# A change to a kernel

A Trainium2 kernel in raw Bass. Each change is traced through the code before it is run; then its result is given, and at the end why.

## The inputs

From the reference program:

~~~python
D_MODEL = 1024
BATCH = 1
SEQ = 256
DEPTH = 2
PLE_DIM = 256
N_EVEN = (DEPTH + 1) // 2
N_ODD = DEPTH // 2
D_FF = 2816
NORM_EPS = 1e-6
LN_EPS = 1e-5
GM_CHUNK = 128
GM_HEADS = 8
GM_HEAD_DIM = 128
GM_WIDTH = GM_HEADS * GM_HEAD_DIM
SSD_HEAD_DIM = 64
SSD_HEADS = 16
SSD_INNER = SSD_HEADS * SSD_HEAD_DIM
SSD_GROUPS = 2
SSD_STATE = 128
SSD_CONV = 4
SSD_CHUNK = 128
SSD_CONV_CH = SSD_INNER + 2 * SSD_GROUPS * SSD_STATE
HYB_IN = 2 * GM_WIDTH + SSD_INNER + SSD_CONV_CH + SSD_HEADS
HYB_OUT = GM_WIDTH + SSD_INNER
MLA_HEADS = 16
MLA_NOPE = 128
MLA_ROPE = 64
MLA_V = 128
MLA_Q_LORA = 256
MLA_KV_LORA = 128
MLA_QK = MLA_NOPE + MLA_ROPE
MLA_IN = MLA_Q_LORA + MLA_KV_LORA + MLA_ROPE
ROPE_BASE = 10000.0
ATTN_BLOCK = 128
kernel_name = "hybrid_gmlp_ssd_mla_macaron"
~~~

The reference program's inputs, by name, type and shape:

~~~text
x: float32 [1, 256, 1024]
p: float32 [2, 1, 256, 256]
positions: int32 [1, 256]
ffn1_pre_g: float32 [2, 1024]
ffn1_w_in: float32 [2, 1024, 5632]
ffn1_w_down: float32 [2, 2816, 1024]
ffn1_post_g: float32 [2, 1024]
mix_pre_g: float32 [2, 1024]
mix_post_g: float32 [2, 1024]
ffn2_pre_g: float32 [2, 1024]
ffn2_w_in: float32 [2, 1024, 5632]
ffn2_w_down: float32 [2, 2816, 1024]
ffn2_post_g: float32 [2, 1024]
ple_pre_g: float32 [2, 1024]
ple_w_gate: float32 [2, 1024, 1024]
ple_w_proj: float32 [2, 256, 1024]
ple_post_g: float32 [2, 1024]
hyb_w_in: float32 [1, 1024, 4624]
gm_ln_g: float32 [1, 1024]
gm_ln_b: float32 [1, 1024]
gm_w_s: float32 [1, 8, 128, 128]
gm_b_s: float32 [1, 8, 128]
ssd_conv_w: float32 [1, 4, 1536]
ssd_conv_b: float32 [1, 1536]
ssd_dt_bias: float32 [1, 16]
ssd_a_log: float32 [1, 16]
ssd_d: float32 [1, 16]
ssd_norm_g: float32 [1, 1024]
hyb_w_out: float32 [1, 2048, 1024]
mla_w_in: float32 [1, 1024, 448]
mla_q_norm_g: float32 [1, 256]
mla_kv_norm_g: float32 [1, 128]
mla_w_uq: float32 [1, 256, 3072]
mla_w_ukv: float32 [1, 128, 4096]
mla_w_out: float32 [1, 2048, 1024]
~~~

## The kernel

This version passes the check below. Parts that the changes do not touch are left out, as marked.

~~~python
from contextlib import ExitStack
import numpy as np
import concourse.bass as bass
from concourse import mybir
D = 1024
SEQ = 256
P = 128
D_FF = 2816
PLE = 256
BANK = 512
UNIT = 2048
RING = 5
KT = D // P
EPS = 1e-6
# ... lines 15 to 20 left out
HEADS = 16
NOPE, ROPE, VD = 128, 64, 128
Q_LORA, KV_LORA = 256, 128
# ... lines 24 to 28 left out
def hybrid_trunk(nc, stages, a, out):
# ... lines 30 to 39 left out
    with ctx:
        base = 16512
        at = [base]
        def place(name, shape, dt=f32, offset=None):
            size = int(np.prod(shape[1:])) * (2 if dt == bf16 else 4)
            if offset is None:
                offset = at[0]
                at[0] += (size + 31) // 32 * 32
            return nc.alloc_sbuf_tensor_at(name, shape, dt, offset=offset)
# ... lines 49 to 54 left out
        c_at = at[0]
# ... lines 56 to 63 left out
        ident = place("ident", [P, P])
# ... lines 65 to 68 left out
        cosT = place("cosT", [P, 2, ROPE // 2])
        sinT = place("sinT", [P, 2, ROPE // 2])
# ... lines 71 to 89 left out
        PS = ctx.enter_context(nc.psum_tensor("PS", [P, 8, BANK], f32))
        A, B, C, T = 0, 1, 2, 3
# ... lines 92 to 94 left out
        def sem(name):
            if name not in sems:
                sems[name] = ctx.enter_context(nc.semaphore(name))
            return sems[name]
# ... lines 99 to 105 left out
        def link(eng, name, ins):
            chains[name] += 1
            ins.then_inc(sem(name), 1)
            eng.wait_ge(sem(name), chains[name])
# ... lines 110 to 115 left out
        def split_hi(act, n):
# ... lines 117 to 119 left out
            act.activation(WH[:, n % RING, :], raw[:, n % RING, :], ACT.Copy).then_inc(sem("w_hi"), 1)
        def split_lo(dve, n):
# ... lines 122 to 124 left out
            dve.tensor_tensor(WL[:, n % RING, :], raw[:, n % RING, :], WH[:, n % RING, :],
                              ALU.subtract).then_inc(sem("w_lo"), 1)
        def splitter(eng, split):
            done = [0]
            def split_to(n):
                while done[0] <= n:
                    split(eng, done[0])
                    done[0] += 1
# ... lines 133 to 139 left out
        def tok(t):
            return slice(t * P, (t + 1) * P)
# ... lines 142 to 152 left out
        def wide(pe, n, t, bank, xh, xl, kt, start, stop, done=None, middle=None):
# ... lines 154 to 167 left out
        def col(s, t, what):
            c = (2 * s + t) * 8 + what
            return stat[:, c:c + 1]
        SQ, RS = 0, 1
# ... lines 172 to 183 left out
        def post_square(act, s, t):
# ... lines 185 to 187 left out
            for b in range(2):
# ... lines 189 to 194 left out
                elif stages[s][0] == "mla":
                    act.wait_ge(sem("ml_sq"), 2)
                else:
                    act.wait_ge(sem("pre_sq"), 2 * s + 2)
                act.activation(junk[:, half(b)], src, ACT.Square, scale=1.0 / 32 / post_factor(s),
                               accum_out=col(s, t, POST_SQ + b)).then_inc(sem("post_sq"), 1)
# ... lines 201 to 205 left out
        def pre_square(act, s, t):
            h_ready(act, s, t)
            if t:
                act.wait_ge(sem("pre_sq"), 2 * s + 1)
                if stages[s][0] == "mla":
                    act.wait_ge(sem("ml_sq"), 1)
# ... lines 212 to 215 left out
        def inverse_rms(pool, s, t):
            pool.wait_ge(sem("pre_sq"), 2 * s + t + 1)
            link(pool, "pool_chain", pool.tensor_scalar(col(s, t, RS), col(s, t, SQ), 1.0, EPS, ALU.mult, ALU.add))
            if stages[s][0] == "ffn":
                link(pool, "pool_chain", pool.tensor_scalar(col(s, t, POST_EPS), col(s, t, RS),
                                                            EPS / post_factor(s) ** 2, None, ALU.mult))
            pool.tensor_tensor(col(s, t, RS), col(s, t, RS), nhalf[:, 0:1], ALU.pow).then_inc(sem("pre_rs"), 1)
# ... lines 223 to 241 left out
        def update_h(dve, s, t, b):
            dve.wait_ge(sem("post_y"), 4 * s + 2 * t + b + 1)
            dve.scalar_tensor_tensor(h[:, t, half(b)], hn[:, t, half(b)], col(s, t, POST_RS), h[:, t, half(b)],
                                     ALU.mult, ALU.add).then_inc(sem("h_new"), 1)
# ... lines 246 to 285 left out
        def x_high(act, s, t, halves=(0, 1)):
            for a_ in halves:
                act.wait_ge(sem("x_tr"), 4 * s + 2 * t + a_ + 1)
                act.activation(x_half(XH, t, a_), x_psum(s, t, a_), ACT.Copy).then_inc(sem("x_hi"), 1)
# ... lines 290 to 294 left out
        def first_x_high(act, t, a_):
# ... lines 296 to 298 left out
            for q in range(4):
                kt = 4 * a_ + q
                ins = act.activation(XH[:, kt, tok(t)], PS[:, x_bank(0, t, a_), q * P:(q + 1) * P], ACT.Copy,
                                     scale=qg_cols[:, kt:kt + 1])
# ... lines 303 to 310 left out
        def load_table(act, func):
            act.activation(mark[:, 4:5], nhalf[:, 0:1], func)
# ... lines 313 to 329 left out
        def first_part_hi(act, n, part):
            act.wait_ge(sem(f"w_part{2 * n + part}"), 16)
            act.activation(unit_part(WH, n, part), unit_part(raw, n, part), ACT.Copy).then_inc(sem("w_part_hi"), 1)
# ... lines 333 to 500 left out
        def ffn_mult(dve, f, n):
            for t in range(2):
                ffn_product_done(dve, "up", f, t, n)
                dve.wait_ge(sem("silu"), 2 * f + t + 1)
                dve.tensor_tensor(act_h[:, t, :], PS[:, (C, A)[t], :], sg[:, t, :], ALU.mult).then_inc(sem("acted"), 1)
# ... lines 506 to 509 left out
        def ffn_high(act, f):
            act.wait_ge(sem("h_tr"), f + 1)
            act.activation(h_tile(HH), h_bank(), ACT.Copy).then_inc(sem("h_hi"), 1)
        def ffn_low(dve, f):
            dve.wait_ge(sem("h_hi"), f + 1)
            dve.tensor_tensor(h_tile(HL), h_bank(), h_tile(HH), ALU.subtract).then_inc(sem("h_lo"), 1)
        def rs_row_act(act, f):
            act.wait_ge(sem("rs_tr"), f + 1)
            act.activation(rs_row[:, :], PS[:, 6, 0:SEQ], ACT.Copy).then_inc(sem("rs_there"), 1)
# ... lines 519 to 536 left out
        def block_high(act, f, v):
            act.wait_ge(sem("b_act"), block_count(f, v))
            act.activation(BH[:, v % SLOTS, :], actb[:, v % 2, :], ACT.Copy).then_inc(sem("b_hi"), 1)
# ... lines 540 to 543 left out
        def ffn_act(act, s, done, split_to):
# ... lines 545 to 561 left out
            for p in range(8):
# ... lines 563 to 572 left out
                if p == 6 and s + 1 < NS and stages[s + 1][0] == "ple":
                    act.wait_ge(sem("p_loaded"), 16 * (stages[s + 1][1] + 1))
                    act.activation(p_hi[:, :, :], p_raw[:, :, :], ACT.Copy).then_inc(sem("p_hi"), 1)
# ... lines 576 to 641 left out
        def ple_sigmoid(act, s, t, b):
# ... lines 643 to 648 left out
            act.activation(gsb[:, t, half(b)], PS[:, n, :], ACT.Sigmoid, scale=col(s, t, RS)).then_inc(sem("ple_sig"), 1)
# ... lines 650 to 699 left out
        CW, CB, BS = smc(0, 48), smc(48, 12), smc(60, 8)
# ... lines 701 to 726 left out
        def hyb_pe(pe, s):
# ... lines 728 to 810 left out
            def transpose_out(src, t, done):
                for q in range(8):
                    ins = pe.transpose(PS[:, CT + q // 4, (q % 4) * P:(q % 4 + 1) * P],
                                       src[:, t, q * P:(q + 1) * P], ident[:, :])
                ins.then_inc(sem(done), 1)
            def out_unit(j, t):
                if j == 0:
                    pe.wait_ge(sem("hy_mixv"), t + 1)
                    pe.wait_ge(sem("hy_yalo"), t + 1)
                if j == 4:
                    pe.wait_ge(sem("hy_ylo"), t + 1)
                wide(pe, u + 18 + j, t, 4 + 2 * t, CH, CL, 2 * j, j == 0, j == 7, "out_done" if j == 7 else None,
                     middle=next_x(pe, s) if (j, t) == (7, 1) else None)
# ... lines 824 to 831 left out
            for kt in range(KT):
                ins = product(pe, PS[0:HEADS, P1, 0:SEQ], dt_hi[:, kt, :], dt_lo[:, kt, :], XH[:, kt, :], XL[:, kt, :],
# ... lines 834 to 837 left out
            for t in range(2):
                ins = pe.transpose(PS[:, P1, t * HEADS:(t + 1) * HEADS], dtT[:, tok(t)], ident[0:HEADS, 0:HEADS])
# ... lines 840 to 844 left out
            pe.matmul(PS[:, C, 0:32], tri[:, :], DA, start=True, stop=True)
            pe.matmul(PS[:, C, 32:48], tri[:, P - 1:P].broadcast_to([P, P]), DA[:, 0:HEADS], start=True, stop=True)\
# ... lines 847 to 855 left out
            for g in range(2):
                pe.transpose(PS[:, C, g * P:(g + 1) * P], cx[:, 8 + g, 3:3 + P], ident[:, :])
# ... lines 858 to 881 left out
            out_unit(0, 0)
            diagonal(0, 1)
            transpose_ya(1)
            out_unit(1, 0)
            out_unit(0, 1)
            cumulated(1, 0)
            out_unit(1, 1)
            cumulated(1, 1)
            out_unit(2, 0)
# ... lines 891 to 901 left out
            out_unit(2, 1)
            transpose_y(0)
            out_unit(3, 0)
            out_unit(3, 1)
            transpose_y(1)
            for j, t in lagged(range(4, 8)):
                out_unit(j, t)
        def hyb_act(act, s, done, split_to):
            u = first[s]
            def evacuate(idx):
                act.wait_ge(sem("w_used"), u + 2 * idx + 2)
                if idx in XBC:
                    if idx:
                        act.wait_ge(sem("hy_trx"), idx)
                    dst, f = xt[:, :, :], ACT.Copy
                elif idx in Z:
                    dst, f = zs[:, :, (idx - 3) * BANK:(idx - 2) * BANK], ACT.Silu
                elif idx in V:
                    dst, f = vt[:, :, (idx - 5) * BANK:(idx - 4) * BANK], ACT.Gelu_apprx_tanh
                else:
                    if idx == 8:
                        act.wait_ge(sem("hy_trx"), 3)
                    dst, f = ug[:, idx - 7, :, :], ACT.Gelu_apprx_tanh
                if idx == 0:
                    act.wait_ge(sem("pre_rs"), 2 * s + 2)
                for t in range(2):
                    ins = act.activation(dst[:, t, :], PS[:, PAIR[idx] + t, :], f, scale=col(s, t, RS))
                ins.then_inc(sem("hy_ev"), 1)
            def first_tap(j):
# ... lines 931 to 935 left out
                for q in range(4):
                    c = 4 * j + q
                    ins = act.activation(ca[:, q, :], cx[:, c, 0:SEQ], ACT.Identity, bias=CB[:, c:c + 1],
                                         scale=CW[:, 4 * c:4 * c + 1])
# ... lines 940 to 943 left out
            def decay(n):
                act.wait_ge(sem("hy_seg"), n + 1)
                act.activation(Eg[:, n % 2, :, :], Eg[:, n % 2, :, :], ACT.Exp).then_inc(sem("hy_exp"), 1)
            def copy_xs(t):
                act.wait_ge(sem("hy_back"), t + 1)
                act.activation(xs[:, t, :], flat_pair(CT), ACT.Copy).then_inc(sem("hy_xs"), 1)
            def out_high(t, base, tr, hi):
                act.wait_ge(sem(tr), t + 1)
                act.activation(CH[:, base:base + 8, tok(t)],
                               pair(CT).rearrange("p a (k n) -> p (a k) n", n=P), ACT.Copy).then_inc(sem(hi), 1)
            split_to(u + 3)
            act.wait_ge(sem("hy_dtw"), 16)
            act.activation(dt_hi[:, :, :], dt_w[:, :, :], ACT.Copy).then_inc(sem("hy_dth"), 1)
            act.wait_ge(sem("hy_small"), 32)
            act.activation(NEGA, ALOG, ACT.Exp).then_inc(sem("hy_al"), 1)
# ... lines 959 to 975 left out
            act.activation(EX, NA, ACT.Exp).then_inc(sem("hy_ex"), 1)
# ... lines 977 to 983 left out
            act.activation(DTE, DTE, ACT.Exp)
            act.activation(EA, ACS[:, HEADS:2 * HEADS], ACT.Exp).then_inc(sem("hy_dte"), 1)
# ... lines 986 to 994 left out
            act.activation(Btok[:, :], PS[:, C, 0:2 * P], ACT.Copy).then_inc(sem("hy_bt"), 1)
# ... lines 996 to 1017 left out
            act.activation(stT[:, :, :], pair(CT), ACT.Copy).then_inc(sem("hy_stv"), 1)
# ... lines 1019 to 1023 left out
        def hyb_dve(dve, s, done, split_to):
            u = first[s]
            def chain(ins):
                link(dve, "dve_chain", ins)
# ... lines 1028 to 1031 left out
            def taps(j, which):
# ... lines 1033 to 1036 left out
                for tap in which:
                    for q in range(4):
                        c = 4 * j + q
                        ins = dve.scalar_tensor_tensor(ca[:, q, :], cx[:, c, tap:tap + SEQ], CW[:, 4 * c + tap:4 * c + tap + 1],
                                                       ca[:, q, :], ALU.mult, ALU.add)
# ... lines 1042 to 1045 left out
            def segment(t, g):
# ... lines 1047 to 1052 left out
                c = t * HEADS + g * GH
                chain(dve.tensor_tensor(Eg[:, g, :, :], flat_pair(CT).rearrange("p (h l) -> p h l", h=GH),
                                        per_head(ACS[:, c:c + GH], GH, P), ALU.subtract))
                dve.tensor_scalar(Eg[:, g, :, :], Eg[:, g, :, :], 0.0, None, ALU.min).then_inc(sem("hy_seg"), 1)
            def weigh(t, g):
                n = 2 * t + g
                dve.wait_ge(sem("hy_exp"), n + 1)
                dve.tensor_tensor(Eg[:, g, :, :], Eg[:, g, :, :],
                                  cbm[:, n, :].unsqueeze(1).broadcast_to([P, GH, P]), ALU.mult)\
                   .then_inc(sem("hy_G"), 1)
            def times_dt(t):
                dve.wait_ge(sem("hy_xs"), t + 1)
                dve.tensor_tensor(heads(xd[:, t, :]), heads(flat_pair(CT)),
                                  per_head(DT[:, t * HEADS:(t + 1) * HEADS], HEADS, 64), ALU.mult)\
# ... lines 1067 to 1074 left out
            def normalise(c):
                dve.wait_ge(sem("hy_mv"), c + 1)
                dve.wait_ge(sem("hy_rv"), c + 1)
                for r in range(8):
                    v = vt[:, c, r * P:(r + 1) * P]
                    ins = dve.tensor_scalar(v, v, MV[:, 2 * r:2 * r + 1], RV[:, r:r + 1], ALU.subtract, ALU.mult)
                ins.then_inc(sem("hy_vn"), 1)
                dve.wait_ge(sem("hy_vn"), c + 1)
            def gate_v(c):
                dve.wait_ge(sem("hy_mix"), c + 1)
                b = (P1, P2)[c]
                dve.tensor_tensor(heads(vt[:, c, :], 8), heads(flat_pair(b), 8), per_head(BS, 8, P), ALU.add)\
# ... lines 1087 to 1091 left out
            def out_low(t, base, hi, lo):
                dve.wait_ge(sem(hi), t + 1)
                dve.tensor_tensor(CL[:, base:base + 8, tok(t)], pair(CT).rearrange("p a (k n) -> p (a k) n", n=P),
                                  CH[:, base:base + 8, tok(t)], ALU.subtract).then_inc(sem(lo), 1)
            def gated(t):
                dve.wait_ge(sem("hy_yd"), 2 * t + 2)
                dve.wait_ge(sem("hy_skip"), t + 1)
                dve.tensor_tensor(xs[:, t, :], flat_pair(P0), xs[:, t, :], ALU.add).then_inc(sem("hy_y"), 1)
                if t:
                    dve.wait_ge(sem("hy_y"), 3)
                    chain(dve.tensor_tensor(xs[:, t, :], xs[:, t, :], yo[:, :], ALU.add))
# ... lines 1103 to 1107 left out
            dve.tensor_tensor(dt_lo[:, :, :], dt_w[:, :, :], dt_hi[:, :, :], ALU.subtract).then_inc(sem("hy_dtl"), 1)
# ... lines 1109 to 1119 left out
            dve.tensor_copy(dtT[:, :], PS[0:HEADS, P1, 0:SEQ]).then_inc(sem("hy_dtc"), 1)
# ... lines 1121 to 1125 left out
            for t in range(2):
                hs = slice(t * HEADS, (t + 1) * HEADS)
                ins = dve.scalar_tensor_tensor(X0[:, hs], PS[:, P1, hs], col(s, t, RS), DTB, ALU.mult, ALU.add)
# ... lines 1129 to 1133 left out
            chain(dve.tensor_scalar(S1, EX, 2.0, None, ALU.add))
# ... lines 1135 to 1139 left out
            for c in terms[7:0:-1]:
                chain(dve.scalar_tensor_tensor(PO, PO, c, S2, ALU.add, ALU.mult))
            chain(dve.scalar_tensor_tensor(PO, PO, terms[0], S1, ALU.add, ALU.mult))
            chain(dve.scalar_tensor_tensor(DT, X0, 0.0, PO, ALU.max, ALU.add))
            dve.wait_ge(sem("hy_al"), 1)
            dve.scalar_tensor_tensor(DA.rearrange("p (t h) -> p t h", t=2), DT.rearrange("p (t h) -> p t h", t=2), -1.0,
                                     NEGA.unsqueeze(1).broadcast_to([P, 2, HEADS]), ALU.mult, ALU.mult)\
# ... lines 1147 to 1150 left out
            dve.tensor_copy(ACS, PS[:, C, 0:48]).then_inc(sem("hy_acv"), 1)
            dve.wait_ge(sem("hy_acv"), 1)
            dve.tensor_tensor(DTE, ACS[:, 32:48], ACS[:, 0:HEADS], ALU.subtract).then_inc(sem("hy_dea"), 1)
# ... lines 1154 to 1158 left out
            dve.tensor_tensor(heads(xde[:, :]), heads(xd[:, 0, :]), per_head(DTE, HEADS, 64), ALU.mult)
# ... lines 1160 to 1166 left out
            dve.tensor_tensor(cbm[:, :, :], PS[:, T, :].rearrange("p (n l) -> p n l", l=P),
                              tri[:, :].unsqueeze(1).broadcast_to([P, 4, P]), ALU.mult).then_inc(sem("hy_cbm"), 1)
# ... lines 1169 to 1200 left out
            dve.tensor_tensor(heads(yo[:, :]), heads(flat_pair(CT)), per_head(EA, HEADS, 64), ALU.mult)\
# ... lines 1202 to 1210 left out
        def hyb_early(pool):
# ... lines 1212 to 1216 left out
            pool.tensor_tensor(wsT[:, :, :], wsT[:, :, :], tri[:, :].unsqueeze(1).broadcast_to([P, 8, P]), ALU.mult)\
                .then_inc(sem("hy_wsm"), 1)
        def hyb_pool(pool, s):
# ... lines 1220 to 1224 left out
            for t in range(2):
                pool.wait_ge(sem("hy_xs"), t + 1)
                pool.tensor_tensor(heads(xs[:, t, :]), heads(xs[:, t, :]), per_head(DV, HEADS, 64), ALU.mult)\
                    .then_inc(sem("hy_skip"), 1)
            for c in range(2):
# ... lines 1230 to 1232 left out
                link(pool, "pool_chain", pool.tensor_scalar(RV, MV.rearrange("p (h q) -> p h q", q=2)[:, :, 1], LN_EPS, None,
                                                            ALU.add))
# ... lines 1235 to 1238 left out
                link(pool, "pool_chain", pool.tensor_tensor(vt[:, c, :], vt[:, c, :], gm_g[:, :], ALU.mult))
                pool.tensor_tensor(vt[:, c, :], vt[:, c, :], gm_b[:, :], ALU.add).then_inc(sem("hy_v"), 1)
            pool.wait_ge(sem("w_used"), first[s] + 18)
            pool.dma_start(ng[:, :], a["ssd_g"].partition_broadcast(P)).then_inc(sem("hy_ng"), 16)
            for t in range(2):
                pool.wait_ge(sem("hy_ysq"), 2 * t + 2)
                ms, rs = GQ[:, 2 * t:2 * t + 2], GQ[:, 4 + 2 * t:6 + 2 * t]
                link(pool, "pool_chain", pool.tensor_scalar(rs, ms, 1.0 / 512, EPS, ALU.mult, ALU.add))
                pool.tensor_tensor(rs, rs, nhalf[:, 0:2], ALU.pow).then_inc(sem("hy_yrs"), 1)
        HALF = ROPE // 2
        kT = place("kT", [P, HEADS, SEQ], offset=x_at)
        o = s_at
        qT = place("qT", [P, HEADS, SEQ], offset=o); o += 16384
        vv = place("vv", [P, 2, HEADS * VD], offset=o); o += 16384
        qrT = place("qrT", [P, 8, SEQ], offset=o); o += 8192
        krT = place("krT", [P, 2, SEQ], offset=o); o += 2048
# ... lines 1255 to 1260 left out
        cn = place("cn", [P, 2, BANK], offset=c_at)
        cTH = place("cTH", [P, 3, SEQ], f32r, offset=c_at + 4096)
        cTL = place("cTL", [P, 3, SEQ], f32r, offset=c_at + 4096 + 3072)
        cg = place("cg", [P, Q_LORA + KV_LORA], offset=c_at + 10240)
        ra = place("ra", [P, HEADS, HALF], offset=c_at + 12288)
# ... lines 1266 to 1284 stand in the diff
            return PS[:, lo:lo + 2, :]
        def piece_emptied(pe, n):
            for m in range(n - 1, -1, -1):
                if PIECES[m][0] == PIECES[n][0]:
# ... lines 1289 to 1291 left out
        def piece_ready(eng, s, n):
            if PIECES[n][2] is None:
                eng.wait_ge(sem("ml_X"), sum(PIECES[i][2] is None for i in range(n + 1)))
            else:
                eng.wait_ge(sem("w_used"), first[s] + PIECES[n][2] + 1)
        def piece_filled(ins, n):
            ins.then_inc(sem("ml_X" if PIECES[n][2] is None else "w_used"), 1)
        def mla_pe(pe, s):
# ... lines 1300 to 1308 stand in the diff
                split_done(pe, u + j)
                wh = whole(WH, u + j).rearrange("p (k n) -> p k n", k=4)
# ... lines 1311 to 1317 stand in the diff
                    kt = 4 * j + q
                    ins = product(pe, PS[:, 2 * t, 0:448], XH[:, kt, tok(t)], XL[:, kt, tok(t)],
                                  wh[:, q, 0:448], wl[:, q, 0:448], kt == 0, kt == KT - 1)
                if t == 1:
                    ins.then_inc(sem("w_used"), 1)
                elif j == 1:
# ... lines 1324 to 1330 stand in the diff
                for c in range(2):
                    for q in range(2):
                        ins = product(pe, PS[:, PIECES[n][0][c], :], cTH[:, q, tok(t)], cTL[:, q, tok(t)],
                                      wh[:, q, c * BANK:(c + 1) * BANK], wl[:, q, c * BANK:(c + 1) * BANK],
                                      q == 0, q == 1)
                piece_filled(ins, n)
# ... lines 1337 to 1342 stand in the diff
                    ins = product(pe, PS[:, PIECES[n][0][c], :], cTH[:, 2, tok(t)], cTL[:, 2, tok(t)],
                                  whole(WH, u + 3)[:, cols], whole(WL, u + 3)[:, cols], True, True)
                piece_filled(ins, n)
            def turned(n, unit, kts, h0, base):
                piece_emptied(pe, n)
                split_done(pe, unit)
                wh = whole(WH, unit).rearrange("p (k n) -> p k n", k=kts)
                wl = whole(WL, unit).rearrange("p (k n) -> p k n", k=kts)
                for r in range(4):
                    out_ap = PS[:, PIECES[n][0][r // 2], (r % 2) * SEQ:(r % 2 + 1) * SEQ]
                    w = slice((h0 + r) * P, (h0 + r + 1) * P)
                    for q in range(kts):
                        ins = product(pe, out_ap, wh[:, q, w], wl[:, q, w], cTH[:, base + q, :], cTL[:, base + q, :],
                                      q == 0, q == kts - 1)
                piece_filled(ins, n)
# ... lines 1358 to 1363 stand in the diff
                        ins = pe.transpose(PS[:, PIECES[n][0][r // 2], (r % 2) * SEQ + t * P:(r % 2) * SEQ + (t + 1) * P],
                                           qr[:, t, w:w + P], ident[:, :])
                piece_filled(ins, n)
            rope_queries(0)
            values(0, 0)
            transpose_latents(1)
            values(0, 1)
# ... lines 1371 to 1383 stand in the diff
                for t in range(2):
                    n = (t + 1) * P
                    dst = PS[:, hd % 2, t * P:t * P + n]
                    pe.matmul(dst, qT[:, hd, tok(t)], kT[:, hd, 0:n], start=True, stop=False)
                    ins = pe.matmul(dst, qrT[:, hd // 2, tok(t)], krT[:, hd % 2, 0:n], start=False, stop=True)
                ins.then_inc(sem("ml_S"), 1)
            def transpose_probabilities(hd):
# ... lines 1391 to 1393 left out
                for q in range(3):
                    ins = pe.transpose(PS[:, C, q * P:(q + 1) * P], pr[:, hd % 2, q * P:(q + 1) * P], ident[:, :])
                ins.then_inc(sem("ml_PT"), 1)
            def weighted_values(hd):
                pe.wait_ge(sem("ml_PTe"), hd + 1)
                if hd % 2 == 0 and hd:
                    pe.wait_ge(sem("ml_Olo"), hd // 2)
                lo = (hd % 2) * SEQ
                w = slice(hd * VD, (hd + 1) * VD)
                pe.matmul(PS[:, T, lo:lo + SEQ], vv[:, 0, w], pT[:, hd % 2, 0:SEQ], start=True, stop=False)
                ins = pe.matmul(PS[:, T, lo + P:lo + SEQ], vv[:, 1, w], pT[:, hd % 2, SEQ:3 * P], start=False, stop=True)
                ins.then_inc(sem("ml_O"), 1)
            def out_unit(j, t):
                pe.wait_ge(sem("ml_Olo"), j + 1)
                wide(pe, u + 7 + j, t, 4 + 2 * t, CH, CL, 2 * j, j == 0, j == 7, "out_done" if j == 7 else None,
                     middle=next_x(pe, s) if (j, t) == (7, 1) else None)
# ... lines 1410 to 1438 stand in the diff
        def empty(n, op):
            def four(tile, h0):
                return tile[:, h0:h0 + 4, :].rearrange("p (a h) n -> p a (h n)", a=2)
# ... lines 1442 to 1451 stand in the diff
        def mla_act(act, s, done, split_to):
            u = first[s]
            split_to(u + 3)
            def latent_squares(t):
# ... lines 1456 to 1459 left out
                act.wait_ge(sem("pre_rs"), 2 * s + t + 1)
                act.wait_ge(sem("pre_sq"), 2 * s + t + 1)
                act.activation(junk[:, 0:Q_LORA], PS[:, 2 * t, 0:Q_LORA], ACT.Square, scale=col(s, t, RS),
# ... lines 1463 to 1468 stand in the diff
                   .then_inc(sem("ml_chi"), 1)
# ... lines 1470 to 1475 stand in the diff
            pre_square(act, s, 1)
            split_to(u + 4)
            latents_high(0)
            latent_squares(1)
            split_to(u + 5)
            take(V00)
            latents_high(1)
            take(V01)
# ... lines 1484 to 1498 stand in the diff
                    p = pr[:, hd % 2, t * P:t * P + (t + 1) * P]
                    c = 2 * hd + t
                    ins = act.activation(p, p, ACT.Exp, bias=NMX[:, c:c + 1], scale=SCALE, accum_out=SUM[:, c:c + 1])
                ins.then_inc(sem("ml_exp"), 1)
            def copy_pT(hd):
                act.wait_ge(sem("ml_PT"), hd + 1)
                if hd >= 2:
                    act.wait_ge(sem("ml_O"), hd - 1)
# ... lines 1507 to 1520 stand in the diff
            split_to(u + 16)
        def mla_dve(dve, s, done, split_to):
            u = first[s]
            def rotate(x, y, t, n, tmp):
# ... lines 1525 to 1537 stand in the diff
                link(dve, "dve_chain", dve.tensor_tensor(z_, x0, sn, ALU.mult))
# ... lines 1539 to 1565 stand in the diff
                rotate(piece_view(n).rearrange("p b (n a h) -> p b n a h", a=2, h=HALF),
                       qr[:, t, :].rearrange("p (b n a h) -> p b n a h", b=2, a=2, h=HALF), t, HEADS, tmp)\
                    .then_inc(sem("ml_qr"), 1)
                dve.wait_ge(sem("ml_qr"), t + 1)
            def take(n):
                piece_ready(dve, s, n)
                empty(n, dve.tensor_copy).then_inc(sem("ml_XD"), 1)
            def maxima(hd):
# ... lines 1574 to 1576 left out
                for t in range(2):
                    c = 2 * hd + t
                    n = (t + 1) * P
                    ins = dve.tensor_tensor_reduce(out=pr[:, hd % 2, t * P:t * P + n], in0=PS[:, hd % 2, t * P:t * P + n],
                                                   in1=cmask[:, 2 * P - n:2 * P], scale=1.0, scalar=-3.0e38, op0=ALU.add,
# ... lines 1582 to 1586 left out
            def normalise(hd):
                dve.wait_ge(sem("ml_exp"), hd + 1)
                r = SUM[:, 2 * hd:2 * hd + 2]
                link(dve, "dve_chain", dve.reciprocal(r, r))
                for t in range(2):
                    p = pr[:, hd % 2, t * P:t * P + (t + 1) * P]
                    c = 2 * hd + t
# ... lines 1594 to 1626 stand in the diff
                dve.wait_ge(sem("ml_Ohi"), j + 1)
                dve.tensor_tensor(CL[:, 2 * j:2 * j + 2, :], PS[:, T, :].rearrange("p (k n) -> p k n", n=SEQ),
                                  CH[:, 2 * j:2 * j + 2, :], ALU.subtract).then_inc(sem("ml_Olo"), 1)
            split_to(u + 15)
        def mla_early(pool):
            link(pool, "pool_chain", pool.memset(cmask[:, :], 0.0))
            pool.affine_select(out=cmask[:, P:2 * P], in_=cmask[:, P:2 * P], compare_op=ALU.is_ge, fill=NEG,
                               base=0, pattern=[[-1, P]], channel_multiplier=1).then_inc(sem("ml_cm"), 1)
            pool.memset(krT[:, :, :], 0.0).then_inc(sem("ml_kz"), 1)
            pool.dma_start(cg[:, 0:Q_LORA], a["q_g"].partition_broadcast(P)).then_inc(sem("ml_cg"), 16)
# ... lines 1637 to 1651 stand in the diff
        inv = place("inv", [P, HALF], offset=r_at + 64)
        ang = place("ang", [P, 2, HALF], offset=r_at + 256)
        turns = place("turns", [P, 2, HALF], offset=r_at + 512)
        sh = place("sh", [P, 2, HALF], offset=r_at + 768)
# ... lines 1656 to 1663 left out
        def prelude_pool(pool):
            if not has_mla:
                return
            pool.dma_start(rp[:, :], a["positions"]).then_inc(sem("rope_pos"), 16)
            pool.dma_start(inv[:, :], a["inv"].partition_broadcast(P)).then_inc(sem("rope_pos"), 16)
        def prelude_act(act):
            if not has_mla:
                return
            act.wait_ge(sem("rope_arg"), 1)
            act.activation(sinT[:, :, :], ang[:, :, :], ACT.Sin)
            act.activation(sh[:, :, :], ang[:, :, :], ACT.Sin, scale=0.5).then_inc(sem("rope_sin"), 1)
        def prelude_dve(dve):
            if not has_mla:
                return
            def chain(ins):
                link(dve, "dve_chain", ins)
            dve.wait_ge(sem("rope_pos"), 32)
# ... lines 1681 to 1684 left out
            chain(dve.tensor_scalar(turns[:, :, :], ang[:, :, :], float(1 / (2 * np.pi)), MAGIC, ALU.mult, ALU.add))
            chain(dve.tensor_scalar(turns[:, :, :], turns[:, :, :], MAGIC, None, ALU.subtract))
            for part in parts:
                chain(dve.scalar_tensor_tensor(ang[:, :, :], turns[:, :, :], -part, ang[:, :, :], ALU.mult, ALU.add))
            dve.tensor_scalar(ang[:, :, :], ang[:, :, :], LIMIT, -LIMIT, ALU.min, ALU.max).then_inc(sem("rope_arg"), 1)
        def prelude_dve_end(dve):
            if not has_mla:
                return
            dve.wait_ge(sem("rope_sin"), 1)
            link(dve, "dve_chain", dve.tensor_tensor(sh[:, :, :], sh[:, :, :], sh[:, :, :], ALU.mult))
            dve.tensor_scalar(cosT[:, :, :], sh[:, :, :], -2.0, 1.0, ALU.mult, ALU.add).then_inc(sem("rope_done"), 1)
# ... lines 1696 to 1702 left out
        def _(sp):
# ... lines 1704 to 1706 left out
            sp.dma_start(h[:, 0, :], a["x"][tok(0), :]).then_inc(sem("x_loaded0"), 16)
# ... lines 1708 to 1710 left out
            sp.dma_start(h[:, 1, :], a["x"][tok(1), :]).then_inc(sem("x_loaded1"), 16)
# ... lines 1712 to 1715 left out
            for t in range(2):
                for b in range(2):
                    h_ready(sp, NS, t, b)
                    sp.dma_start(out[tok(t), half(b)], h[:, t, half(b)]).then_inc(sem("stored"), 16)
            sp.wait_ge(sem("stored"), 64)
        @block.gpsimd
        def _(pool):
            pool.memset(zeros[:, :], 0.0).then_inc(sem("zeros"), 1)
            pool.memset(ident[:, :], 0.0)
            pool.memset(tri[:, :], 1.0)
            link(pool, "pool_chain", pool.memset(nhalf[:, :], -0.5))
            pool.affine_select(out=ident[:, :], in_=ident[:, :], compare_op=ALU.not_equal, fill=1.0, base=0,
# ... lines 1728 to 1771 left out
def units_of(w, kts, cols):
    K, N = w.shape
    v = w.reshape(K // (kts * P), kts, P, N // cols, cols)
    return v.transpose(3, 0, 2, 1, 4).reshape(-1, P, kts * cols)
def ffn_units(w_in, w_down):
    gate, up = w_in[:, :D_FF], w_in[:, D_FF:]
    out, down = [], units_of(w_down, 2, D)
    for w in (gate, up):
        out.append(units_of(w[:, :CHUNK], 4, CHUNK))
    both = np.concatenate([gate[:, CHUNK:].reshape(D, -1, 1, P), up[:, CHUNK:].reshape(D, -1, 1, P)], axis=2)
    blocks = units_of(both.reshape(D, -1), KT, 2 * P)
# ... lines 1783 to 1787 left out
def hybrid_units(w_in, w_out):
# ... lines 1789 to 1791 left out
    return [units_of(c, 4, CHUNK) for c in (xbc, z, v, u)] + [units_of(w_out, 2, D)]
def mla_units(w_in, w_uq, w_ukv, w_out):
    pad = np.zeros((D, BANK - w_in.shape[1]), w_in.dtype)
    q = w_uq.reshape(Q_LORA, HEADS, NOPE + ROPE)
    kv = w_ukv.reshape(KV_LORA, HEADS, NOPE + VD)
# ... lines 1797 to 1804 stand in the diff
    conv_w = w["ssd_conv_w"][0].T.reshape(CONV_CH // P, P, 4).transpose(1, 0, 2).reshape(P, -1)
    conv_b = w["ssd_conv_b"][0].reshape(CONV_CH // P, P).T
    inv = np.float32(1.0) / np.float32(ROPE_BASE) ** (np.arange(0, ROPE, 2, dtype=np.float32) / np.float32(ROPE))
    return {
        "dt_w": dt_w.reshape(KT, P, HEADS).transpose(1, 0, 2),
# ... lines 1810 to 1817 left out
        "positions": w["positions"][0].reshape(2, P).T,
        "inv": inv,
    }
def stream_of(stages, w):
    out = []
    for kind, i in stages:
# ... lines 1824 to 1826 left out
        elif kind == "ple":
            out.append(units_of(w["ple_w_proj"][i], 2, D))
            out.append(units_of(w["ple_w_gate"][i], 2, D))
        elif kind == "hyb":
# ... lines 1831 to 1841 left out
def kernel(**inputs):
# ... lines 1843 to 1845 left out
    arrays = {
# ... lines 1847 to 1849 left out
        "pre_g0": gains_of(STAGES, w, "pre")[0].reshape(KT, P).T,
# ... lines 1851 to 1858 left out
    out = nc.dram_tensor("out", (SEQ, D), mybir.dt.float32, kind="ExternalOutput").ap()
    hybrid_trunk(nc, STAGES, aps, out)
    r = _run(nc, [arrays], core_ids=[0])
    return r.results[0]["out"].reshape(1, SEQ, D)
~~~

## The check

Each version is built for the chip and then run in the instruction-level simulator with its race detector on. The run must end, and the outputs must be finite and agree with the reference within bounds. A version can fail by a data race, a semaphore race, a deadlock, NaN or inf, wrong values, a read of memory that it has not written, or a refusal by the build. The simulator fills memory that was never written with NaN and refuses most reads of bytes that still belong to an earlier tile.

## Change 1, to the kernel above

~~~diff
--- before.py
+++ after.py
@@ -1266,19 +1266,21 @@
         rb = place("rb", [P, HEADS, HALF], offset=c_at + 14336)
         rc = place("rc", [P, HEADS, HALF], offset=c_at + 16384)
         rd = place("rd", [P, HEADS, HALF], offset=c_at + 18432)
+        krs = place("krs", [P, 2, ROPE], offset=c_at + 20480)
+        kw = place("kw", [P, 4, 2, HALF], offset=c_at + 20992)
         LSQ, LRS = msm[:, 0:4], msm[:, 4:8]
         NMX, SUM = msm[:, 8:72], msm[:, 72:136]
         MAXS = msm[:, 136:200]
         for name in ("ml_in", "ml_cm", "ml_kz", "ml_cg", "ml_sq", "ml_rs", "ml_cn", "ml_tr", "ml_chi", "ml_clo", "ml_krT", "ml_pa",
                      "ml_pv", "ml_S", "ml_mx", "ml_nm", "ml_exp", "ml_P", "ml_PT", "ml_PTe", "ml_O", "ml_Ohi", "ml_Olo",
-                     "ml_qr", "ml_qrt", "rope_pos", "rope_arg", "rope_sin", "rope_done", "ml_X", "ml_XA", "ml_XD"):
+                     "ml_qr", "ml_qrt", "ml_ms", "ml_kr", "ml_krr", "ml_krt", "rope_pos", "rope_arg", "rope_sin", "rope_done", "ml_X", "ml_XA", "ml_XD"):
             sem(name)
         PA, PB, PC, PD = (4, 5), (6, 7), (0, 1), (2, 3)
-        ROPE0, V00, V01, ROPE1, V10, V11, K0, K1, K2, K3, Q0, Q1, R0, R1, Q2, Q3 = range(16)
+        ROPE0, V00, V01, ROPE1, V10, V11, Q0, Q1, R0, K0, K1, K2, K3, Q2, R1, Q3 = range(16)
         PIECES = [(PA, "turn", None), (PB, "act", None), (PC, "act", None), (PD, "turn", 2), (PB, "act", None),
-                  (PC, "act", 3), (PA, "act", None), (PB, "dve", None), (PC, "act", None), (PD, "dve", 4),
-                  (PA, "act", None), (PB, "dve", 5), (PC, "act", None), (PD, "dve", None), (PA, "act", None),
-                  (PB, "dve", 6)]
+                  (PC, "act", 3), (PA, "act", None), (PB, "dve", 4), (PA, "act", None), (PC, "act", None),
+                  (PB, "dve", None), (PA, "act", None), (PB, "dve", 5), (PA, "act", None), (PB, "dve", None),
+                  (PB, "act", 6)]
         DONE = {"turn": "ml_qr", "act": "ml_XA", "dve": "ml_XD"}
         def piece_view(n):
             lo = PIECES[n][0][0]
@@ -1300,9 +1302,15 @@
             u = first[s]
             def transpose_latents(t):
                 pe.wait_ge(sem("ml_cn"), t + 1)
-                for q in range(4):
+                for q in range(3):
                     ins = pe.transpose(PS[:, 2 * t + 1, q * P:(q + 1) * P], cn[:, t, q * P:(q + 1) * P], ident[:, :])
                 ins.then_inc(sem("ml_tr"), 1)
+            def transpose_rotary_key():
+                pe.wait_ge(sem("ml_krr"), 1)
+                pe.wait_ge(sem("ml_qr"), 2)
+                for t in range(2):
+                    ins = pe.transpose(PS[:, C, tok(t)], cn[:, t, 384:512], ident[:, :])
+                ins.then_inc(sem("ml_krt"), 1)
             for j, t in lagged(range(2)):
                 if (j, t) == (0, 1):
                     transpose_x(pe, s, 1, (1,))
@@ -1311,7 +1319,7 @@
                 wl = whole(WL, u + j).rearrange("p (k n) -> p k n", k=4)
                 x_there(pe, s, t, j)
                 for q in range(4):
-                    if (j, t, q) == (1, 0, 3):
+                    if (j, t, q) == (1, 0, 2):
                         transpose_x(pe, s, 1, (0,))
                     if (j, t, q) == (1, 1, 3):
                         transpose_latents(0)
@@ -1324,7 +1332,9 @@
                     ins.then_inc(sem("ml_in"), 1)
             def rope_queries(t):
                 n = (ROPE0, ROPE1)[t]
-                pe.wait_ge(sem("ml_krT"), t + 1)
+                pe.wait_ge(sem("ml_clo"), t + 1)
+                if t:
+                    pe.wait_ge(sem("ml_kr"), 2)
                 split_done(pe, u + 2)
                 wh = whole(WH, u + 2).rearrange("p (k n) -> p k n", k=2)
                 wl = whole(WL, u + 2).rearrange("p (k n) -> p k n", k=2)
@@ -1337,6 +1347,8 @@
             def values(t, part):
                 n = ((V00, V01), (V10, V11))[t][part]
                 piece_emptied(pe, n)
+                if n == V01:
+                    pe.wait_ge(sem("ml_kr"), 1)
                 split_done(pe, u + 3)
                 for c in range(2):
                     cols = slice((2 * part + c) * BANK, (2 * part + c + 1) * BANK)
@@ -1358,6 +1370,7 @@
             def transpose_ropes(part):
                 n = (R0, R1)[part]
                 piece_emptied(pe, n)
+                pe.wait_ge(sem("ml_qr"), 2)
                 for r in range(4):
                     for t in range(2):
                         w = (4 * part + r) * P
@@ -1371,13 +1384,16 @@
             rope_queries(1)
             values(1, 0)
             values(1, 1)
-            for i in range(4):
-                turned(K0 + i, u + 4, 1, 4 * i, 2)
-            turned(Q0, u + 5, 2, 0, 0)
-            turned(Q1, u + 5, 2, 4, 0)
+            def keys(i):
+                turned((K0, K1, K2, K3)[i], u + 5, 1, 4 * i, 2)
+            def queries(i):
+                turned((Q0, Q1, Q2, Q3)[i], u + 4 if i < 2 else u + 6, 2, 4 * (i % 2), 0)
+            queries(0)
+            queries(1)
+            transpose_rotary_key()
             transpose_ropes(0)
-            transpose_ropes(1)
-            turned(Q2, u + 6, 2, 0, 0)
+            keys(0)
+            keys(1)
             def scores(hd):
                 if hd >= 2:
                     pe.wait_ge(sem("ml_mx"), hd - 1)
@@ -1410,29 +1426,39 @@
             def wait_emptied(upto):
                 pe.wait_ge(sem("ml_XA"), sum(who == "act" for _, who, _ in PIECES[:upto + 1]))
                 pe.wait_ge(sem("ml_XD"), sum(who == "dve" for _, who, _ in PIECES[:upto + 1]))
-            wait_emptied(R0)
+            wait_emptied(K0)
+            pe.wait_ge(sem("ml_krT"), 1)
             scores(0)
             scores(1)
-            turned(Q3, u + 6, 2, 4, 0)
-            wait_emptied(R1)
+            keys(2)
             for j in range(8):
                 if j == 1:
+                    wait_emptied(Q2)
+                if j == 2:
                     wait_emptied(Q3)
                 transpose_probabilities(2 * j)
                 if j < 7:
                     scores(2 * j + 2)
-                if j:
+                if j == 0:
+                    keys(3)
+                if j == 1:
+                    transpose_ropes(1)
+                if 0 < j < 7:
                     out_unit(j - 1, 0)
+                if j == 7:
+                    out_unit(5, 1)
                 transpose_probabilities(2 * j + 1)
                 if j < 7:
                     scores(2 * j + 3)
                 weighted_values(2 * j)
-                if j == 7:
-                    weighted_values(2 * j + 1)
-                if j > 1:
+                if j == 0:
+                    queries(2)
+                if j == 1:
+                    queries(3)
+                if 1 < j < 7:
                     out_unit(j - 2, 1)
-                if j < 7:
-                    weighted_values(2 * j + 1)
+                weighted_values(2 * j + 1)
+            out_unit(6, 0)
             out_unit(7, 0)
             out_unit(6, 1)
             out_unit(7, 1)
@@ -1442,10 +1468,10 @@
             if n in (V00, V01, V10, V11):
                 t, part = n // V10, n % 2 == (0 if n < V10 else 1)
                 dst = vv[:, t, part * 1024:(part + 1) * 1024].rearrange("p (a n) -> p a n", a=2)
-            elif n < Q0:
+            elif n in (K0, K1, K2, K3):
                 dst = four(kT, 4 * (n - K0))
             elif n in (R0, R1):
-                dst = four(qrT, 4 * (n - R0))
+                dst = four(qrT, 4 * (R0, R1).index(n))
             else:
                 dst = four(qT, 4 * (Q0, Q1, Q2, Q3).index(n))
             return op(dst, piece_view(n))
@@ -1463,6 +1489,8 @@
                                accum_out=LSQ[:, t:t + 1])
                 act.activation(junk[:, Q_LORA:Q_LORA + KV_LORA], PS[:, 2 * t, Q_LORA:Q_LORA + KV_LORA], ACT.Square,
                                scale=col(s, t, RS), accum_out=LSQ[:, 2 + t:3 + t]).then_inc(sem("ml_sq"), 1)
+                act.activation(krs[:, t, :], PS[:, 2 * t, 384:448], ACT.Copy, scale=col(s, t, RS))\
+                   .then_inc(sem("ml_kr"), 1)
             def latents_high(t):
                 act.wait_ge(sem("ml_tr"), t + 1)
                 act.activation(cTH[:, :, tok(t)], PS[:, 2 * t + 1, 0:384].rearrange("p (k n) -> p k n", n=P), ACT.Copy)\
@@ -1470,6 +1498,11 @@
             def take(n):
                 piece_ready(act, s, n)
                 empty(n, lambda dst, src: act.activation(dst, src, ACT.Copy)).then_inc(sem("ml_XA"), 1)
+            def rotary_key():
+                act.wait_ge(sem("ml_krt"), 1)
+                act.wait_ge(sem("ml_kz"), 1)
+                act.activation(krT[0:ROPE, 0, :], PS[0:ROPE, C, 0:SEQ], ACT.Copy)
+                act.activation(krT[ROPE:P, 1, :], PS[ROPE:P, C, 0:SEQ], ACT.Copy).then_inc(sem("ml_krT"), 1)
             x_high(act, s, 1, (0,))
             latent_squares(0)
             x_high(act, s, 1, (1,))
@@ -1484,15 +1517,13 @@
             split_to(u + 6)
             take(V10)
             take(V11)
+            take(Q0)
+            split_to(u + 7)
+            rotary_key()
+            take(R0)
             take(K0)
-            split_to(u + 7)
-            take(K2)
+            load_table(act, ACT.Exp)
             split_to(u + 8)
-            take(Q0)
-            take(R0)
-            take(Q2)
-            load_table(act, ACT.Exp)
-            split_to(u + 9)
             def exponentials(hd):
                 act.wait_ge(sem("ml_nm"), hd + 1)
                 for t in range(2):
@@ -1507,14 +1538,17 @@
                 act.activation(pT[:, hd % 2, :], PS[:, C, 0:3 * P], ACT.Copy).then_inc(sem("ml_PTe"), 1)
             exponentials(0)
             exponentials(1)
+            take(K2)
             for j in range(8):
                 copy_pT(2 * j)
                 if j < 7:
                     exponentials(2 * j + 2)
-                split_to(max(u + 8 + j, u + 10))
+                split_to(u + 8 + j)
                 copy_pT(2 * j + 1)
                 if j < 7:
                     exponentials(2 * j + 3)
+                if j < 2:
+                    take((Q2, Q3)[j])
                 act.wait_ge(sem("ml_O"), 2 * j + 2)
                 act.activation(CH[:, 2 * j:2 * j + 2, :], PS[:, T, :].rearrange("p (k n) -> p k n", n=SEQ), ACT.Copy)\
                    .then_inc(sem("ml_Ohi"), 1)
@@ -1525,13 +1559,10 @@
                 c = cosT[:, t, :].unsqueeze(1).broadcast_to([P, n, HALF])
                 sn = sinT[:, t, :].unsqueeze(1).broadcast_to([P, n, HALF])
                 w, x_, y_, z_ = (m[:, 0:n, :] for m in tmp)
-                if n == 1:
-                    x0, x1, y0, y1 = x[:, :, 0, :], x[:, :, 1, :], y[:, :, 0, :], y[:, :, 1, :]
-                else:
-                    def two(v):
-                        return v.rearrange("p (b n) h -> p b n h", b=2)
-                    c, sn, w, x_, y_, z_ = (two(v) for v in (c, sn, w, x_, y_, z_))
-                    x0, x1, y0, y1 = x[:, :, :, 0, :], x[:, :, :, 1, :], y[:, :, :, 0, :], y[:, :, :, 1, :]
+                def two(v):
+                    return v.rearrange("p (b n) h -> p b n h", b=2)
+                c, sn, w, x_, y_, z_ = (two(v) for v in (c, sn, w, x_, y_, z_))
+                x0, x1, y0, y1 = x[:, :, :, 0, :], x[:, :, :, 1, :], y[:, :, :, 0, :], y[:, :, :, 1, :]
                 dve.tensor_tensor(w, x0, c, ALU.mult)
                 dve.tensor_tensor(x_, x1, sn, ALU.mult)
                 dve.tensor_tensor(y_, x1, c, ALU.mult)
@@ -1539,27 +1570,21 @@
                 dve.tensor_tensor(y0, w, x_, ALU.subtract)
                 return dve.tensor_tensor(y1, y_, z_, ALU.add)
             tmp = (ra, rb, rc, rd)
+            def latent_means(t):
+                dve.wait_ge(sem("ml_sq"), t + 1)
+                dve.tensor_scalar(LRS[:, t:t + 1], LSQ[:, t:t + 1], 1.0 / Q_LORA, EPS, ALU.mult, ALU.add)
+                dve.tensor_scalar(LRS[:, 2 + t:3 + t], LSQ[:, 2 + t:3 + t], 1.0 / KV_LORA, EPS, ALU.mult, ALU.add)\
+                   .then_inc(sem("ml_ms"), 1)
             def latents(t):
                 dve.wait_ge(sem("ml_rs"), t + 1)
                 q, kv = slice(0, Q_LORA), slice(Q_LORA, Q_LORA + KV_LORA)
                 dve.scalar_tensor_tensor(cn[:, t, q], PS[:, 2 * t, q], LRS[:, t:t + 1], cg[:, q], ALU.mult, ALU.mult)
-                dve.scalar_tensor_tensor(cn[:, t, kv], PS[:, 2 * t, kv], LRS[:, 2 + t:3 + t], cg[:, kv], ALU.mult, ALU.mult)
-                kr = ra[:, 2 + 2 * t:4 + 2 * t, :]
-                link(dve, "dve_chain", rotate(PS[:, 2 * t, 384:448].rearrange("p (n a h) -> p n a h", n=1, a=2),
-                                              kr.unsqueeze(1), t, 1, tmp))
-                for twice in range(2):
-                    lo = 384 + 64 * twice
-                    ins = dve.tensor_scalar(cn[:, t, lo:lo + 64], kr.rearrange("p a h -> p (a h)"), col(s, t, RS), None,
-                                            ALU.mult)
-                ins.then_inc(sem("ml_cn"), 1)
+                dve.scalar_tensor_tensor(cn[:, t, kv], PS[:, 2 * t, kv], LRS[:, 2 + t:3 + t], cg[:, kv], ALU.mult, ALU.mult)\
+                   .then_inc(sem("ml_cn"), 1)
             def latents_low(t):
                 dve.wait_ge(sem("ml_chi"), t + 1)
                 dve.tensor_tensor(cTL[:, :, tok(t)], PS[:, 2 * t + 1, 0:384].rearrange("p (k n) -> p k n", n=P),
-                                  cTH[:, :, tok(t)], ALU.subtract)
-                if t == 0:
-                    dve.wait_ge(sem("ml_kz"), 1)
-                dve.tensor_copy(krT[0:ROPE, 0, tok(t)], PS[0:ROPE, 2 * t + 1, 384:512])
-                dve.tensor_copy(krT[ROPE:P, 1, tok(t)], PS[ROPE:P, 2 * t + 1, 384:512]).then_inc(sem("ml_krT"), 1)
+                                  cTH[:, :, tok(t)], ALU.subtract).then_inc(sem("ml_clo"), 1)
             def turn(t):
                 n = (ROPE0, ROPE1)[t]
                 piece_ready(dve, s, n)
@@ -1594,33 +1619,34 @@
                     ins = dve.tensor_scalar(p, p, SUM[:, c:c + 1], None, ALU.mult)
                 ins.then_inc(sem("ml_P"), 1)
             split_to(u + 2)
+            latent_means(0)
             dve.wait_ge(sem("ml_cg"), 32)
             latents(0)
             latents_low(0)
-            split_to(u + 4)
+            split_to(u + 3)
+            latent_means(1)
             latents(1)
-            split_to(u + 5)
             latents_low(1)
             turn(0)
+            split_to(u + 4)
             turn(1)
+            split_to(u + 5)
+            take(Q1)
             split_to(u + 6)
             take(K1)
-            take(K3)
             split_to(u + 7)
-            take(Q1)
-            split_to(u + 8)
-            take(R1)
             dve.wait_ge(sem("ml_cm"), 1)
             maxima(0)
             maxima(1)
             normalise(0)
             normalise(1)
-            take(Q3)
             for j in range(8):
                 if j < 7:
                     maxima(2 * j + 2)
                     normalise(2 * j + 2)
-                split_to(max(u + 8 + j, min(u + 9 + j, u + 10)))
+                if j < 2:
+                    take((K3, R1)[j])
+                split_to(u + 7 + j)
                 if j < 7:
                     maxima(2 * j + 3)
                     normalise(2 * j + 3)
@@ -1637,15 +1663,24 @@
             pool.dma_start(cg[:, Q_LORA:Q_LORA + KV_LORA], a["kv_g"].partition_broadcast(P)).then_inc(sem("ml_cg"), 16)
         def mla_pool(pool, s):
             for t in range(2):
-                pool.wait_ge(sem("ml_sq"), t + 1)
-                pool.tensor_scalar(LRS[:, t:t + 1], LSQ[:, t:t + 1], 1.0 / Q_LORA, EPS, ALU.mult, ALU.add)
-                link(pool, "pool_chain", pool.tensor_scalar(LRS[:, 2 + t:3 + t], LSQ[:, 2 + t:3 + t], 1.0 / KV_LORA, EPS,
-                                                            ALU.mult, ALU.add))
+                pool.wait_ge(sem("ml_ms"), t + 1)
                 both = LRS[:, t:t + 3:2]
                 link(pool, "pool_chain", pool.tensor_tensor(both, both, nhalf[:, 0:2], ALU.pow))
                 pool.tensor_scalar(both, both, col(s, t, RS), None, ALU.mult).then_inc(sem("ml_rs"), 1)
                 if t == 0:
                     inverse_rms(pool, s, 1)
+            pool.wait_ge(sem("ml_kr"), 2)
+            pool.wait_ge(sem("ml_cn"), 2)
+            x0, x1 = krs[:, :, 0:HALF], krs[:, :, HALF:ROPE]
+            pool.tensor_tensor(kw[:, 0, :, :], x0, cosT[:, :, :], ALU.mult)
+            pool.tensor_tensor(kw[:, 1, :, :], x1, sinT[:, :, :], ALU.mult)
+            pool.tensor_tensor(kw[:, 2, :, :], x1, cosT[:, :, :], ALU.mult)
+            link(pool, "pool_chain", pool.tensor_tensor(kw[:, 3, :, :], x0, sinT[:, :, :], ALU.mult))
+            for twice in range(2):
+                lo = 384 + ROPE * twice
+                pool.tensor_tensor(cn[:, :, lo:lo + HALF], kw[:, 0, :, :], kw[:, 1, :, :], ALU.subtract)
+                ins = pool.tensor_tensor(cn[:, :, lo + HALF:lo + ROPE], kw[:, 2, :, :], kw[:, 3, :, :], ALU.add)
+            ins.then_inc(sem("ml_krr"), 1)
         r_at = s_at + 16384
         rp = place("rp", [P, 2], i32, offset=r_at)
         rf = place("rf", [P, 2], offset=r_at + 32)
@@ -1797,8 +1832,9 @@
     return [units_of(np.concatenate([w_in, pad], axis=1), 4, BANK),
             units_of(q[:, :, NOPE:].reshape(Q_LORA, HEADS * ROPE), 2, D),
             units_of(kv[:, :, NOPE:].reshape(KV_LORA, HEADS * VD), 1, UNIT),
+            units_of(q[:, :, :NOPE].reshape(Q_LORA, HEADS * NOPE), 2, D)[0:1],
             units_of(kv[:, :, :NOPE].reshape(KV_LORA, HEADS * NOPE), 1, UNIT),
-            units_of(q[:, :, :NOPE].reshape(Q_LORA, HEADS * NOPE), 2, D),
+            units_of(q[:, :, :NOPE].reshape(Q_LORA, HEADS * NOPE), 2, D)[1:2],
             units_of(w_out, 2, D)]
 def mixer_arrays(w):
     dt_w = w["hyb_w_in"][0][:, 2 * GM_W + SSD_IN + CONV_CH:]
~~~

### Trace

1. The hunks in order.
- New tiles krs and kw; new semaphores ml_ms, ml_kr, ml_krr, ml_krt; PIECES renumbered.
- Latent transposes shrink from four to three, and a rotary-key transpose into bank C is added. One x transpose moves from q=3 to q=2.
- rope_queries waits for ml_clo and ml_kr, V01 for ml_kr, transpose_ropes for ml_qr.
- keys and queries are reordered, with K2, K3, Q2, R1 and Q3 moved among the attention heads.
- out_unit is reordered at j=7, and `empty` is re-indexed.
- ScalarE gains the krs copy and rotary_key; takes and splits are re-timed.
- VectorE loses the one-head rotate and the krT copies and gains latent_means; its takes are re-timed.
- Pool rotates the key. The weight stream places the first nope-query half at unit 4, keys at 5, the second half at 6.

2. Space. krs is 2*64*4 = 512 bytes, from c_at+20480 to 20992; kw is 4*2*32*4 = 1024, ending at 22016. rd is 2048 bytes from 18432, ending exactly at 20480, so these neighbours do not overlap. What else lies there is set in left-out lines. Nothing is added through the growing cursor.

3. Piece numbering. Q0=6 PA, Q1=7 PB, R0=8 PA, K0=9 PC, K1=10 PB, K2=11 PA, K3=12 PB, Q2=13 PA, R1=14 PB, Q3=15 PB. TensorE issues Q0, Q1, R0, K0, K1, K2, K3, Q2, R1, Q3: index order, so the ml_X counts agree. The w_used pieces are ROPE1(2), V11(3), Q1(4), K3(5), Q3(6), also in unit order. ScalarE takes V00, V01, V10, V11, Q0, R0, K0, K2, Q2, Q3 and VectorE takes Q1, K1, K3, R1; both match their subsequences.

4. `empty` and the weights. V: n=1 gives t 0, part 0; n=2 part 1; n=4 t 1, part 0; n=5 part 1. K uses n-K0 = 0..3. R uses the tuple index. `[0:1]` is heads 0-7; queries(0) and (1) read u+4 with h0 0 and 4, queries(2) and (3) read u+6. keys(i) read u+5 with 4*i. The destinations agree with the units.

5. Early banks. Could V01, writing banks 0 and 1, overrun the t=0 latents? ScalarE's last read of bank 0 increments ml_kr, awaited by `if n == V01`. VectorE's reads precede ml_cn, awaited before the latent transpose; bank 1 is released through ml_clo. ROPE1 in banks 2 and 3 waits ml_clo 2 and ml_kr 2. Those overwrites are ordered.

6. Is there a collision between the two readers of bank 2t? ScalarE increments ml_sq and then runs `act.activation(krs[:, t, :], PS[:, 2 * t, 384:448]`. VectorE's latents reads columns 0:384 of that bank after ml_rs, which descends from ml_sq, not ml_kr. The Trainium skill on PSUM counts even two reads by different engines in one bank and quadrant as a collision. No semaphore orders this pair in the printed lines. Between ml_sq and the VectorE read stand two VectorE scalar ops, a Pool pow with its own wait, a Pool multiply and two semaphore hops, while the 64-column copy directly follows the square. Overlap is therefore unlikely, and no byte is written by either. It stays a possible fault, not a certain one.

7. Statistics. latent_means writes LRS columns t and 2+t; the increment is on the later op of one FIFO engine. Pool reads `LRS[:, t:t + 3:2]` after ml_ms, then ml_rs returns it to VectorE. The two t values use disjoint columns.

8. Pool rotation. It waits ml_kr 2 (both krs rows) and ml_cn 2. cosT is written on VectorE; the removed rotate stood before ml_cn and already read it there, so the cosT write precedes ml_cn. sinT is ScalarE's, before ml_kr. All operands are SBUF. The fourth product is linked, and Pool partitions are the same in writer and reader. The formulas x0*c - x1*s and x1*c + x0*s match rotate. Each copy fills 384:448 and 448:512, so all 128 transposed columns are written.

9. Rotary key. The transpose into bank 2 waits ml_krr 1 and ml_qr 2, the latter emptying ROPE1. rotary_key copies partitions 0:64 and 64:128 without changing partition, after ml_kz. TensorE waits ml_krT 1 before scores, so the later probability transposes in bank C are also ordered.

10. Attention readiness. `wait_emptied(K0)` covers Q0, Q1, R0, K0 and all values; heads 0-3 need no more. At j=1 `wait_emptied(Q2)` covers K1, K2, K3 before scores(4). At j=2 `wait_emptied(Q3)` covers R1 and Q3; scores(8) comes at j=3. out_unit(0,0) takes bank 4 after Q2 is emptied, and out_unit(0,1) bank 6 at j=2 after Q3.

11. Deadlock at j=0: K3 needs K1 emptied, done before maxima(0). Q2 needs K2, taken before ScalarE's loop. ScalarE then takes Q2 after exponentials(3), whose scores(3) precede Q2. At j=1 R1 needs K3 emptied; VectorE takes R1 after normalise(4), and scores(4) precede the R1 transpose. Q3 then needs that take, and ScalarE takes Q3 after exponentials(5), with scores(5) issued earlier. No cycle appears.

12. Ring. u+8 needs u+3 (V11); u+9 needs Q1; u+10 needs K3 from j=0; u+11 needs Q3 from j=1. At j=5, u+13 needs out unit 1, finished at j=3. VectorE at j=7 reaches u+14, the last output unit. At j=7 out_unit(5,1) needs ml_Olo 6; the tail orders (6,1) before (7,1). No split waits on a later use.

13. Moved reads of cTH and qr. Q3 now reads cTH during j=1, and R1 reads qr after pr is filled. CH, CL, qr and pr placements are left out. If CH began at c_at with 1024-byte tiles, j=0 and j=1 would touch only its first 4096 bytes, below cTH. No printed line shows an overlap.

14. The forecast is a pass. The riskiest new access is the late Q3 product into PB, closed by `piece_emptied` on R1 and `wait_emptied(Q3)`. The remaining doubts are the unordered pair of reads in step 6, which would make B, and the unprinted placements of step 13.

Verdict before the run: it passes the check (chance of passing: 66 in 100).

### Result

The version failed with a data race.

~~~text
PsumBankConflict: PSUM bank conflict (core 0): DVE READ(PS) and the earlier Activation READ(PS) both use PSUM bank 2, partitions 0-31, and nothing orders them: the earlier instruction is Activation instruction #397 and engine DVE is only synchronized with Activation instructions through #396.
Prior Instruction I-1545 : ACT Activation out=[dt.float32@krs_123_set+64:[[128, 128], [1, 64]]] in=[dt.float32@PS_set+1408:[[4096, 128], [1, 64]], 0, dt.float32@stat_61_set+89:[[128, 128], [1, 1]], 0] func=ActivationFunctionType.Copy  update:S[ml_kr]++1
Current Instruction I-3359 : DVE TensorScalarPtr wait:S[ml_rs]>=2 out=[dt.float32@cn_115_set+512:[[1024, 128], [1, 256]]] in=[dt.float32@PS_set+1024:[[4096, 128], [1, 256]], dt.float32@msm_113_set+5:[[200, 128], [1, 1]], dt.float32@cg_118_set:[[384, 128], [1, 256]]] op0=AluOpType.mult reverse0=False op1=AluOpType.mult reverse1=False apply_transpose=False is_tensor_scalar_addr=False is_scalar_tensor_tensor=True is_tensor_tensor_scan=False negate_second_output=False 
~~~

## Trying a fix

Step 6 found this pair. At t=1 it is Activation #397, the `krs` copy with ml_kr++1, against the DVE read after ml_rs>=2, in bank 2. DVE knows #396 only. Waiting for `ml_kr` in `latents` orders both token halves and keeps the early `ml_sq`.

~~~diff
--- before.py
+++ after.py
@@ -1578,4 +1578,5 @@
             def latents(t):
                 dve.wait_ge(sem("ml_rs"), t + 1)
+                dve.wait_ge(sem("ml_kr"), t + 1)
                 q, kv = slice(0, Q_LORA), slice(Q_LORA, Q_LORA + KV_LORA)
                 dve.scalar_tensor_tensor(cn[:, t, q], PS[:, 2 * t, q], LRS[:, t:t + 1], cg[:, q], ALU.mult, ALU.mult)
~~~

The wait places both VectorE reads of bank 2t after the copy that increments `ml_kr`. That copy depends on nothing VectorE does later, so no cycle arises, and the two increments come in order from one engine, so the counts 1 and 2 are sound. No space or increment is added. The risk left is a second fault hidden behind this one, most likely in the unprinted placements of `qr`, `pr` and `CH`. Chance of passing: 85 in 100.

The patched version passed the check.

The run confirms that the added wait ends the reported conflict and that no second fault stood behind it in the check; the patched version was not run on a chip. The patch cures the fault and keeps the whole change, giving up only the overlap of the `krs` copy with `latents`. Moving the `ml_sq` increment onto that copy, in place of its `ml_kr` increment and with the waits for `ml_kr` turned into waits for `ml_sq`, would be another place. The forecast's risk in the placements of `qr`, `pr` and `CH` was a guess at left-out lines.

## Why change 1 failed

The rule that decides is the Trainium skill's on PSUM: two engines in one bank and quadrant collide, reads against reads included. Before the change, `ml_sq` stood on ScalarE's last printed read of the bank ahead of `latents`, and VectorE read the rotary columns itself in `rotate`.

By the same page a chip would be harmed whenever the two reads overlap: `PSUM_COLLISION` and mostly wrong data. No run shown here tells whether they would overlap in time.

The trace in hindsight. Step 6 found the exact pair and wrote "No semaphore orders this pair". It then weighed the delay between `ml_sq` and the VectorE read, called overlap "unlikely" and the fault "possible". Step 14 forecast a pass on that footing.

The error was to let a guessed delay stand in for an order. The check runs a race detector, and a missing order is enough for it. Step 6's own statement of the read-against-read rule, with the copy placed after the `ml_sq` increment, already decided the case. The remark that "no byte is written by either" carries no weight under that rule.

Step 14 also put the greatest risk on the late Q3 product, yet the patched version passed with that product unchanged. The placements that step 13 left open caused no failure in that run either. The message names t=1; the printed lines do not show why t=0 was not named first.

To carry over. When a change adds a PSUM read after an engine's existing increment, check that any other engine using that bank and quadrant is ordered against the new read, for instance by a wait on that read's own semaphore. Columns that differ, reads on both sides, or a long delay do not replace that order.
